# A change to a kernel

A Trainium2 kernel in Tile for eight cores. Each change is traced through the code before it is run; then its result is given, and at the end why.

## The inputs

From the reference program:

~~~python
D_MODEL = 1024
BATCH = 1
SEQ = 512
DEPTH = 1
GRID_W = 64
NA_HEADS = 8
NA_HEAD_DIM = 64
NA_WIDTH = NA_HEADS * NA_HEAD_DIM
NA_WIN_ROWS = 8
NA_WIN_COLS = 16
DIFF_HEADS = 4
DIFF_HEAD_DIM = 64
DIFF_V_DIM = 2 * DIFF_HEAD_DIM
DIFF_QK = DIFF_HEADS * 2 * DIFF_HEAD_DIM
DIFF_WIDTH = DIFF_HEADS * DIFF_V_DIM
MIX_WIDTH = NA_WIDTH + DIFF_WIDTH
IN_WIDTH = 3 * NA_WIDTH + 2 * DIFF_QK + DIFF_WIDTH
IN_SPLITS = (NA_WIDTH, 2 * NA_WIDTH, 3 * NA_WIDTH, 3 * NA_WIDTH + DIFF_QK, 3 * NA_WIDTH + 2 * DIFF_QK)
ATTN_BLOCK = 128
T5_BUCKETS = 32
T5_MAX_DIST = 128
PEER_HEADS = 8
PEER_NKEYS = 128
PEER_N = PEER_NKEYS * PEER_NKEYS
PEER_DKEY = 256
PEER_TOPK = 16
PEER_CHUNK = 128
LN_EPS = 1e-5
DN_ALPHA = (2.0 * DEPTH) ** 0.25
DN_BETA = (8.0 * DEPTH) ** -0.25
NEG_BIG = -1e30
kernel_name = "hybrid_natten_diffattn_peer_encoder"
_drawn_inputs = setup_float32
def setup_float32(seed: int = 0) -> dict:
    key = jax.random.key(0)
    ks = jax.random.split(key, 24)
    nrm = jax.random.normal
    f32 = jnp.float32
    d = D_MODEL
    return {
        "x": nrm(ks[0], (BATCH, SEQ, d), f32),
        "c": nrm(ks[1], (BATCH, d), f32),
        "w_ada": nrm(ks[2], (DEPTH, d, 6 * d), f32) * (0.2 * d ** -0.5),
        "b_ada": nrm(ks[3], (DEPTH, 6 * d), f32) * 0.01,
        "w_in": nrm(ks[4], (DEPTH, d, IN_WIDTH), f32) * d ** -0.5,
        "w_out": nrm(ks[5], (DEPTH, MIX_WIDTH, d), f32) * (MIX_WIDTH ** -0.5 * DN_BETA),
        "na_rpb": nrm(ks[6], (DEPTH, NA_HEADS, 2 * NA_WIN_ROWS - 1, 2 * NA_WIN_COLS - 1), f32) * 0.1,
        "t5_bias": nrm(ks[7], (T5_BUCKETS, DIFF_HEADS), f32) * 0.1,
        "lambda_q1": nrm(ks[8], (DEPTH, DIFF_HEAD_DIM), f32) * 0.1,
        "lambda_k1": nrm(ks[9], (DEPTH, DIFF_HEAD_DIM), f32) * 0.1,
        "lambda_q2": nrm(ks[10], (DEPTH, DIFF_HEAD_DIM), f32) * 0.1,
        "lambda_k2": nrm(ks[11], (DEPTH, DIFF_HEAD_DIM), f32) * 0.1,
        "diff_subln": 1.0 + 0.02 * nrm(ks[12], (DEPTH, DIFF_V_DIM), f32),
        "ln1_g": 1.0 + 0.02 * nrm(ks[13], (DEPTH, d), f32),
        "ln1_b": 0.02 * nrm(ks[14], (DEPTH, d), f32),
        "w_query": nrm(ks[15], (DEPTH, d, PEER_HEADS * PEER_DKEY), f32) * d ** -0.5,
        "sub_keys": nrm(ks[16], (DEPTH, 2, PEER_NKEYS, PEER_DKEY // 2), f32) * (PEER_DKEY // 2) ** -0.5,
        "expert_down": nrm(ks[17], (DEPTH, PEER_N, d), f32) * d ** -0.5,
        "expert_up": nrm(ks[18], (DEPTH, PEER_N, d), f32) * DN_BETA,
        "ln2_g": 1.0 + 0.02 * nrm(ks[19], (DEPTH, d), f32),
        "ln2_b": 0.02 * nrm(ks[20], (DEPTH, d), f32),
    }
def setup_float32(seed=0):
    import zlib
    import numpy as np
    out = dict(_drawn_inputs(seed))
    spreads = {}
    factors = {'na_rpb': 2.71,
     'lambda_k1': 4.971,
     'lambda_q2': 5.427,
     'diff_subln': 2.797,
     'ln2_g': 2.835,
     'ln2_b': 2.949}
    for name, (base, spread) in spreads.items():
        noise = np.random.default_rng([zlib.crc32(name.encode()), seed]).standard_normal(out[name].shape)
        drawn = base * np.exp(spread * noise) if base else spread * noise
        out[name] = __import__('jax').numpy.asarray(drawn.astype(out[name].dtype))
    for name, factor in factors.items():
        out[name] = (out[name] * factor).astype(out[name].dtype)
    return out
def setup_inputs():
    return {k: jnp.asarray(v).astype(jnp.bfloat16) for k, v in setup_float32(0).items()}
~~~

## The kernel

This version passes the check below.

~~~python
import math
import numpy as np
import ml_dtypes
from concourse import mybir
import concourse.bass as bass
BF = mybir.dt.bfloat16
F32 = mybir.dt.float32
I32 = mybir.dt.int32
AF = mybir.ActivationFunctionType
ALU = mybir.AluOpType
AX = mybir.AxisListType
GROUPS = [list(range(8))]
DN_ALPHA = 2.0 ** 0.25
LAMBDA_INIT = 0.8 - 0.6 * math.exp(0.0)
LN_EPS = 1e-5
NEG = -1e30
CAND = [(0, 1, 16), (1, 1, 8), (2, 2, 5), (4, 4, 3), (8, 8, 1)]
NCAND = sum(n * w for _, n, w in CAND)
def input_shard_spec():
    sh = ("core_a", "core_b", "hbm")
    return {
        "c": (None, sh),
        "w_ada": (None, sh, None),
        "expert_down": (None, sh, None),
        "expert_up": (None, sh, None),
    }
def _t5_onehot():
    rel = np.arange(1024) - 511
    n = np.abs(rel)
    large = 8 + sum((n >= b).astype(int) for b in (12, 16, 23, 32, 46, 64, 91))
    bucket = np.where(rel > 0, 16, 0) + np.where(n < 8, n, large)
    return (np.arange(32)[:, None] == bucket[None, :]).astype(ml_dtypes.bfloat16)
def _const_bf():
    ident = np.eye(128)
    c = np.arange(64)
    start = np.clip(c - 8, 0, 48)
    valid = (c[None, :] >= start[:, None]) & (c[None, :] < start[:, None] + 16)
    mask = np.where(valid, 0.0, NEG)
    mask = np.concatenate([mask[::-1], mask[::-1]], 0)
    z = np.zeros((128, 240))
    z[np.arange(128), 112 + np.arange(128) % 16] = 1.0
    i16 = np.broadcast_to(np.repeat(np.arange(16.0), 64), (128, 1024))
    return (np.concatenate([ident, ident[::-1], mask, z], 1).astype(ml_dtypes.bfloat16), i16.astype(ml_dtypes.bfloat16))
def _const_i32():
    p = np.arange(128)
    comb = 0.5 * ((p[:, None] % 64) == (p[None, :] % 64))
    comb16 = 0.125 * ((p[:, None] % 16) == (p[None, :] % 16))
    f = np.concatenate([np.eye(128), comb, comb16], 1).astype(np.float32).view(np.int32)
    rev = np.broadcast_to(127 - np.arange(128), (128, 128))
    code = []
    for a0, n, w in CAND:
        for a in range(a0, a0 + n):
            for b in range(w):
                code.append(255 - (16 * a + b))
    code = np.broadcast_to(np.array(code), (128, NCAND))
    return np.concatenate([f, rev, code], 1).astype(np.int32)
def kernel(tc, ins, outs):
    nc = tc.nc
    V, S, G, T = nc.vector, nc.scalar, nc.gpsimd, nc.tensor
    ET = mybir.EngineType
    cb, c16 = _const_bf()
    d_bf = nc.inline_tensor(cb, name="k_cbf")
    d_i16 = nc.inline_tensor(c16, name="k_i16")
    d_i32 = nc.inline_tensor(_const_i32(), name="k_ci32")
    d_t5 = nc.inline_tensor(_t5_onehot(), name="k_t5")
    tab = np.zeros((8, 2), np.float32)
    for r in range(8):
        tab[r] = (1.0, 0.0) if r % 2 == 0 else (0.0, -1.0)
    d_tab = nc.inline_tensor(tab, name="k_tab")
    s_rpb = nc.dram_tensor("s_rpb", [16, 128], BF, kind="Internal")
    s_t5 = nc.dram_tensor("s_t5", [1, 1024], BF, kind="Internal")
    s_x1 = nc.dram_tensor("s_x1", [64, 1024], F32, kind="Internal")
    s_mod = nc.dram_tensor("s_mod", [48, 128], F32, kind="Internal")
    def after(later, earlier):
        tc.add_manual_dep(later.ins if hasattr(later, "ins") else later,
                          (earlier.ins if hasattr(earlier, "ins") else earlier).name,
                          mybir.DependencyInfo(mybir.DependencyClass.Sync, mybir.DependencyReason.DATA),
                          reason="order of the loads")
    with tc.sbuf_pool(name="big", bufs=1) as BIG, tc.sbuf_pool(name="sm", bufs=1) as P, \
            tc.psum_pool(name="ps", bufs=1) as PS, tc.manual_schedule(engines={ET.SP, ET.DVE, ET.Pool, ET.PE, ET.Activation}):
        KB = 1024
        def psA(dtype=F32, shape=(128, 512)):
            return PS.tile(list(shape), dtype, name="psA", tag="A", bufs=6)
        def psB(dtype=F32, shape=(128, 512)):
            return PS.tile(list(shape), dtype, name="psB", tag="B", bufs=2)
        def at(kb, shape, dtype, name):
            return BIG.tile(shape, dtype, name=name, offset=int(kb * KB))
        x_sb = at(0, [128, 4, 1024], BF, "x_sb")
        xn = at(8, [128, 4, 1024], BF, "xn")
        hT = at(16, [128, 8, 512], BF, "hT")
        wa_a = at(24, [128, 2048], BF, "wa_a")
        wa_b = at(28, [128, 4096], BF, "wa_b")
        win = at(36, [128, 8, 448], BF, "win")
        wout = at(68, [128, 8, 1024], BF, "wout")
        wq = at(84, [128, 8, 2048], BF, "wq")
        dnT = at(116, [128, 8, 2048], BF, "dnT")
        every = at(148, [128, 8, 8, 64], BF, "every")
        up = at(0, [128, 16, 1024], BF, "up")
        act = at(40, [128, 16, 512], BF, "act")
        Gr = [at(kb, [128, 8, 256], BF, f"Gr{q}") for q, kb in enumerate((56, 60, 72, 76))]
        iota = at(32, [128, 128, 16], BF, "iota")
        oA = [at(84 + 4 * q, [128, 128, 16], BF, f"oA{q}") for q in range(4)]
        oB = [at(100 + 4 * q, [128, 128, 16], BF, f"oB{q}") for q in range(4)]
        Gs = [at(156 + 4 * q, [128, 8, 16, 16], BF, f"Gs{q}") for q in range(4)]
        modga = at(112, [128, 8, 16], F32, "modga")
        modgb = at(113, [128, 8, 32], F32, "modgb")
        recvN = at(170, [64, 8, 64], BF, "recvN")
        recvD = at(166, [64, 8, 128], F32, "recvD")
        cbf = P.tile([128, 560], BF, name="cbf")
        NCI = 512 + NCAND
        ci = P.tile([128, NCI], I32, name="ci")
        onehot = at(64, [32, 1024], BF, "onehot")
        c_sb = P.tile([128, 1], BF, name="c_sb")
        pad = P.tile([16, 128], BF, name="pad")
        t5c = P.tile([32, 1], BF, name="t5c")
        half_t = P.tile([128, 8], F32, name="half_t")
        ident, flip, mask = cbf[:, 0:128], cbf[:, 128:256], cbf[:, 256:320]
        zsel = cbf[:, 320:560]
        i16 = at(36, [128, 16, 64], BF, "i16")
        identf = ci[:, 0:128].bitcast(F32)
        comb = ci[:, 128:256].bitcast(F32)
        comb16 = ci[:, 256:384].bitcast(F32)
        rev, code = ci[:, 384:512], ci[:, 512:]
        for n in range(4):
            nc.sync.dma_start(out=x_sb[:, n, :], in_=ins["x"][0].rearrange("(n p) d -> p n d", p=128)[:, n, :])
        nc.scalar.dma_start(out=c_sb[:], in_=ins["c"][:, :].rearrange("o p -> p o"))
        nc.scalar.dma_start(out=onehot[:], in_=d_t5[:, :])
        nc.sync.dma_start(out=wa_a[:], in_=ins["w_ada"][0][:, 0:2048])
        b48 = P.tile([48, 128], BF, name="b48")
        nc.scalar.dma_start(out=b48[:], in_=ins["b_ada"][0].rearrange("(r c) -> r c", c=128))
        pid = nc.partition_id()
        head = pid // 2
        G.memset(pad[:], 0.0)
        nc.gpsimd.dma_start(out=t5c[:], in_=ins["t5_bias"][:, bass.ds(head, 1)])
        nc.gpsimd.dma_start(out=pad[0:15, 48:79], in_=ins["na_rpb"][0].rearrange("h r c -> r h c")[:, bass.ds(pid, 1), :])
        G.memset(half_t[:], -0.5)
        nc.gpsimd.dma_start(out=s_rpb[:, :], in_=pad[:])
        nc.sync.dma_start(out=cbf[:], in_=d_bf[:, :])
        wv = ins["w_in"][0].rearrange("(k p) e -> p k e", p=128)
        win_dma = []
        def load_win(j, base):
            win_dma.append(nc.sync.dma_start(out=win[:, :, 64 * j:64 * j + 64],
                                             in_=wv[:, :, bass.ds(pid * 64 + base, 64)]))
        load_win(1, 1536)
        load_win(3, 2048)
        load_win(0, 0)
        load_win(2, 512)
        for h in range(2):
            win_dma.append(nc.sync.dma_start(out=wa_b[:, 2048 * h:2048 * h + 2048],
                                             in_=ins["w_ada"][0][:, 2048 + 2048 * h:4096 + 2048 * h]))
        load_win(4, 1024)
        win_dma.append(nc.sync.dma_start(out=win[:, :, 320:448], in_=wv[:, :, bass.ds(head * 128 + 2560, 128)]))
        with tc.collective(replica_groups=GROUPS, shared_outs=[modga[:], modgb[:], recvN[:], recvD[:], every[:]], sems=5) as cc:
            mv = P.tile([128, 4, 2], F32, name="mv")
            st = P.tile([128, 4, 2, 6], F32, name="st")
            rstd = P.tile([128, 4], F32, name="rstd")
            def xstats(n):
                for h in range(2):
                    V.bn_stats(st[:, n, h, :], x_sb[:, n, 512 * h:512 * h + 512])
                V.bn_aggr(mv[:, n, :], st[:, n].rearrange("p a b -> p (a b)"))
            xstats(0)
            ex = P.tile([128, 1], F32, name="ex")
            S.activation(ex[:], c_sb[:], AF.Exp, scale=-1.0)
            V.tensor_scalar_add(ex[:], ex[:], 1.0)
            V.reciprocal(ex[:], ex[:])
            V.tensor_mul(ex[:], ex[:], c_sb[:])
            sc = P.tile([128, 2], BF, name="sc")
            V.tensor_copy(sc[:, 0:1], ex[:])
            V.tensor_sub(sc[:, 1:2], ex[:], sc[:, 0:1])
            xstats(1)
            t5r = at(66, [1, 1024], BF, "t5r")
            for h in range(2):
                pp = psA(shape=(1, 512))
                T.matmul(pp[:], t5c[:], onehot[:, 512 * h:512 * h + 512], start=True, stop=True)
                S.copy(t5r[:, 512 * h:512 * h + 512], pp[:])
            nc.scalar.dma_start(out=s_t5[:, :], in_=t5r[:])
            warm = psB()
            def keep_warm(n):
                for _ in range(n):
                    T.matmul(warm[:], x_sb[:, 0, 0:128], x_sb[:, 0, 0:512], start=True, stop=True)
            def gemv(w, n, name):
                mps = psA(shape=(128, n, 2))
                for j in range(n):
                    T.matmul(mps[:, j, :], w[:, 128 * j:128 * j + 128], sc[:], start=(j == 0), stop=(j == n - 1))
                modl = P.tile([128, n], F32, name=name)
                return modl, V.reduce_sum(modl[:], mps[:], axis=AX.X)
            keep_warm(4)
            nb = P.tile([128, 2], F32, name="nb")
            xstats(2)
            V.tensor_scalar_add(rstd[:, 0:2], mv[:, 0:2, 1], LN_EPS)
            G.tensor_tensor(rstd[:, 0:2], rstd[:, 0:2], half_t[:, 0:2], ALU.pow)
            modl_a, _ = gemv(wa_a, 16, "modl_a")
            xstats(3)
            hold = V.tensor_scalar_add(rstd[:, 2:4], mv[:, 2:4, 1], LN_EPS)
            G.tensor_tensor(rstd[:, 2:4], rstd[:, 2:4], half_t[:, 2:4], ALU.pow)
            V.scalar_tensor_tensor(nb[:], mv[:, 0:2, 0], -1.0, rstd[:, 0:2], ALU.mult, ALU.mult)
            for d in win_dma[4:]:
                after(d, hold)
            inc = cc.remote_dma_broadcast_einops(modga[:], modl_a[:], remote_sem=cc.sems[0], repeat="R p f -> S p R f")
            cc.wait_inc(cc.sems[0], inc, acquire=[modga[:]])
            for n in range(2):
                S.activation(xn[:, n, :], x_sb[:, n, :], AF.Identity, scale=rstd[:, n:n + 1], bias=nb[:, n:n + 1])
            for n in range(2, 4):
                V.tensor_scalar(xn[:, n, :], x_sb[:, n, :], mv[:, n, 0:1], rstd[:, n:n + 1], ALU.subtract, ALU.mult)
            mod = P.tile([128, 48], F32, name="mod")
            modp1 = P.tile([128, 48], F32, name="modp1")
            bT = P.tile([128, 48], F32, name="bT")
            pb = psA(BF, (128, 48))
            T.transpose(pb[:], b48[:], ident[0:48, 0:48])
            S.copy(bT[:], pb[:])
            keep_warm(7)
            pts = [psA(BF, (128, 2, 512)) for _ in range(4)]
            for n in (0, 2, 3, 1):
                for dt in range(8):
                    T.transpose(pts[dt // 2][:, dt % 2, 128 * n:128 * n + 128], xn[:, n, 128 * dt:128 * dt + 128], ident)
            V.reduce_sum(mod[:, 0:16], modga[:].rearrange("p r f -> p f r"), axis=AX.X)
            V.tensor_tensor(mod[:, 0:16], mod[:, 0:16], bT[:, 0:16], ALU.add)
            V.tensor_scalar_add(modp1[:, 0:16], mod[:, 0:16], 1.0)
            for dt in range(8):
                pt = pts[dt // 2][:, dt % 2, :]
                if dt not in (2, 3):
                    V.tensor_scalar(hT[:, dt, :], pt, modp1[:, 8 + dt:9 + dt], mod[:, dt:dt + 1], ALU.mult, ALU.add)
                else:
                    S.activation(hT[:, dt, :], pt, AF.Identity, scale=modp1[:, 8 + dt:9 + dt], bias=mod[:, dt:dt + 1])
            TZ = P.tile([128, 896], BF, name="TZ")
            nc.gpsimd.dma_start(out=TZ[:], in_=bass.AP(s_t5, 0, [[1, 128], [1, 896]]))
            BB = P.tile([128, 14, 64], BF, name="BB")
            for h in range(2):
                nc.gpsimd.dma_start(out=BB[64 * h:64 * h + 64], in_=bass.AP(s_rpb, h * 128, [[1, 64], [128, 14], [1, 64]]))
            lams = P.tile([128, 4, 64], BF, name="lams")
            for j, nm in enumerate(("lambda_q1", "lambda_k1", "lambda_q2", "lambda_k2")):
                nc.gpsimd.dma_start(out=lams[:, j, :], in_=ins[nm][0:1, :].broadcast_to([128, 64]))
            tabs = P.tile([128, 2], F32, name="tabs")
            nc.gpsimd.dma_start(out=tabs[:], in_=d_tab[bass.ds(pid, 1), :].broadcast_to([128, 2]))
            sub = P.tile([64, 128], BF, name="sub")
            nc.gpsimd.dma_start(out=sub[:], in_=ins["diff_subln"][0:1, :].broadcast_to([64, 128]))
            subf = P.tile([64, 128], F32, name="subf")
            G.tensor_scalar_mul(subf[:], sub[:], 1.0 - LAMBDA_INIT)
            BBf = BB[:].rearrange("p u c -> p (u c)")
            def bias(m, qt):
                if m == 0:
                    o = 64 * (6 - 2 * qt)
                    return BBf[:, o:o + 512]
                return TZ[:, 128 * (3 - qt):128 * (3 - qt) + 512]
            ednv = ins["expert_down"][0].rearrange("(i p) d -> p i d", p=128)
            wov = ins["w_out"][0].rearrange("(k p) e -> p k e", p=128)
            wqv = ins["w_query"][0].rearrange("(k p) e -> p k e", p=128)
            bulk = list(win_dma)
            def load(out, in_, depth=2):
                i = nc.sync.dma_start(out=out, in_=in_)
                after(i, bulk[-depth])
                bulk.append(i)
            dnr = {}
            def load_dn(g):
                dnr[g] = at((44, 48, 52, 56, 60, 0, 4, 8)[g], [128, 2, 1024], BF, f"dnr{g}")
                load(dnr[g][:], ednv[:, 2 * g:2 * g + 2, :])
            keys = P.tile([128, 2, 128], BF, name="keys")
            rows = {}
            load_dn(0)
            nc.sync.dma_start(out=ci[:], in_=d_i32[:, :])
            for g in range(1, 4):
                load_dn(g)
            for nm in ("ln1_g", "ln1_b"):
                rows[nm] = P.tile([128, 512], BF, name="row_" + nm)
                for hf in range(2):
                    nc.sync.dma_start(out=rows[nm][64 * hf:64 * hf + 64, :],
                                      in_=ins[nm][0:1, 512 * hf:512 * hf + 512].broadcast_to([64, 512]))
            xo = P.tile([128, 512], BF, name="xo")
            xv = ins["x"][0].rearrange("(q r a) d -> r q a d", q=4, r=8)
            for hf in range(2):
                nc.sync.dma_start(out=xo[64 * hf:64 * hf + 64, :], in_=xv[bass.ds(pid, 1), :, :, 512 * hf:512 * hf + 512])
            for h in range(4):
                load(wout[:, 2 * h:2 * h + 2, :], wov[:, 2 * h:2 * h + 2, :])
            load_dn(4)
            load_dn(5)
            for c0 in (0, 1024):
                for h in range(8):
                    load(wq[:, h, c0:c0 + 1024], wqv[:, h, c0:c0 + 1024], depth=3 if c0 == 0 and h < 2 else 4)
                    if c0 == 0 and h == 1:
                        load_dn(6)
                    if c0 == 0 and h == 3:
                        load_dn(7)
                if c0 == 0:
                    nc.sync.dma_start(out=keys[:], in_=ins["sub_keys"][0].rearrange("p n k -> n p k"))
            qk = at(156, [128, 2, 512], BF, "qk")
            vN = P.tile([128, 4, 64], BF, name="vN")
            vD = P.tile([128, 4, 128], BF, name="vD")
            for j in range(2):
                pp = psA()
                for dt in range(8):
                    T.matmul(pp[:], win[:, dt, 128 * j:128 * j + 128], hT[:, dt, :], start=(dt == 0), stop=(dt == 7))
                if j == 0:
                    S.activation(qk[:, j, :], pp[:], AF.Copy, scale=0.125)
                else:
                    V.tensor_copy(qk[:, j, :], pp[:])
            nm = P.tile([128, 8], F32, name="nm")
            rs_ = P.tile([128, 8], F32, name="rs_")
            rl = P.tile([128, 8], F32, name="rl")
            oN = at(171, [128, 4, 64], BF, "oN")
            oD = at(160, [128, 4, 128], F32, "oD")
            tiles = [(1, qt) for qt in range(4)] + [(0, qt) for qt in range(4)]
            pst, ptt = {}, {}
            def att_s(t):
                m, qt = tiles[t]
                sl = slice(64 * m, 64 * m + 64)
                pp = psA()
                T.matmul(pp[:], qk[sl, 0, 128 * qt:128 * qt + 128], qk[sl, 1, :], start=True, stop=False)
                T.matmul(pp[:], flip, bias(m, qt), start=False, stop=True)
                V.reduce_max(nm[:, t:t + 1], pp[:], axis=AX.X, negate=True)
                pst[t] = at(64 + t % 2, [128, 512], BF, f"pS{t}")
                S.activation(pst[t][:], pp[:], AF.Exp, bias=nm[:, t:t + 1], accum_out=rs_[:, t:t + 1])
            def att_t(t):
                pt = psA(BF, (128, 4, 128))
                for kt in range(4):
                    T.transpose(pt[:, kt, :], pst[t][:, 128 * kt:128 * kt + 128], ident)
                ptt[t] = at(66 + t % 2, [128, 4, 128], BF, f"pT{t}")
                V.tensor_copy(ptt[t][:], pt[:])
                V.reciprocal(rl[:, t:t + 1], rs_[:, t:t + 1])
                if tiles[t][0]:
                    V.tensor_scalar_mul(rl[:, t:t + 1], rl[:, t:t + 1], fac[:])
            def att_o(t):
                m, qt = tiles[t]
                w = 128 if m else 64
                v = vD if m else vN
                po = psA(shape=(128, w))
                for kt in range(4):
                    T.matmul(po[:], ptt[t][:, kt, :], v[:, kt, :], start=(kt == 0), stop=(kt == 3))
                S.activation((oD if m else oN)[:, qt, :], po[:], AF.Copy, scale=rl[:, t:t + 1])
            def vproj(n):
                pp = psA(shape=(128, 192))
                for dt in range(8):
                    T.matmul(pp[:], hT[:, dt, 128 * n:128 * n + 128], win[:, dt, 256:448], start=(dt == 0), stop=(dt == 7))
                V.tensor_copy(vN[:, n, :], pp[:, 0:64])
                S.copy(vD[:, n, :], pp[:, 64:192])
            def row_gates():
                pm = psB(shape=(48, 128))
                T.matmul(pm[:], modp1[:], identf, start=True, stop=True)
                mrow = P.tile([48, 128], F32, name="mrow")
                S.copy(mrow[:], pm[:])
                nc.gpsimd.dma_start(out=s_mod[:, :], in_=mrow[:])
            def load_gate_a():
                for hf in range(2):
                    nc.gpsimd.dma_start(out=gate_a[64 * hf:64 * hf + 64, :],
                                        in_=bass.AP(s_mod, 2 * 1024 + 512 * hf, [[0, 64], [1, 512]]))
            def load_gate_f():
                nc.gpsimd.dma_start(out=gate_f[:], in_=bass.AP(s_mod, 5 * 1024, [[128, 8], [0, 16], [1, 128]]))
            gate_a = P.tile([128, 512], F32, name="gate_a")
            gate_f = P.tile([128, 128], F32, name="gate_f")
            def down_t(i, dve=False, ps=psB):
                t = dnr[i // 2]
                pt = ps(BF, (128, 8, 128))
                for dt in range(8):
                    T.transpose(pt[:, dt, :], t[:, i % 2, 128 * dt:128 * dt + 128], ident)
                (V.tensor_copy if dve else S.copy)(dnT[:, :, 128 * i:128 * i + 128], pt[:])
            lp = P.tile([128, 2, 64], F32, name="lp")
            ls = P.tile([128, 2], F32, name="ls")
            le = P.tile([128, 2], F32, name="le")
            lam = P.tile([128, 1], F32, name="lam")
            def lam_a():
                V.tensor_tensor(lp[:, 0, :], lams[:, 0, :], lams[:, 1, :], ALU.mult)
                V.tensor_tensor(lp[:, 1, :], lams[:, 2, :], lams[:, 3, :], ALU.mult)
                V.reduce_sum(ls[:], lp[:], axis=AX.X)
                S.activation(le[:], ls[:], AF.Exp)
            def lam_b():
                V.tensor_sub(lam[:], le[:, 0:1], le[:, 1:2])
                V.tensor_scalar_add(lam[:], lam[:], LAMBDA_INIT)
                V.scalar_tensor_tensor(fac[:], lam[:], tabs[:, 1:2], tabs[:, 0:1], ALU.mult, ALU.add)
            fac = P.tile([128, 1], F32, name="fac")
            od = at(156, [64, 4, 128], F32, "od")
            sq = at(158, [64, 4, 128], F32, "sq")
            ms = P.tile([64, 4], F32, name="ms")
            odn = P.tile([64, 4, 128], BF, name="odn")
            rd = recvD[:].rearrange("p (h m) e -> p h m e", m=2)
            def mod_b():
                modl_b, _ = gemv(wa_b, 32, "modl_b")
                inc = cc.remote_dma_broadcast_einops(modgb[:], modl_b[:], remote_sem=cc.sems[4], repeat="R p f -> S p R f")
                cc.wait_inc(cc.sems[4], inc, acquire=[modgb[:]])
            def mod_c():
                V.reduce_sum(mod[:, 16:48], modgb[:].rearrange("p r f -> p f r"), axis=AX.X)
                V.tensor_tensor(mod[:, 16:48], mod[:, 16:48], bT[:, 16:48], ALU.add)
                V.tensor_scalar_add(modp1[:, 16:48], mod[:, 16:48], 1.0)
            ods = at(162, [64, 4, 128], F32, "ods")
            mod_b()
            for t in range(11):
                if t < 8:
                    att_s(t)
                if t == 0:
                    lam_a()
                if t in (1, 2):
                    vproj(2 * t - 2)
                    vproj(2 * t - 1)
                if t == 2:
                    lam_b()
                    V.tensor_tensor(BB[:], BB[:], mask.unsqueeze(1).broadcast_to([128, 14, 64]), ALU.add)
                if 2 <= t <= 9:
                    att_t(t - 2)
                if t >= 3:
                    att_o(t - 3)
                if t == 6:
                    inc2 = cc.remote_dma_broadcast_einops(recvD[:], oD[:], remote_sem=cc.sems[2],
                                                          rearrange="R (S a) q e -> S (q a) R e", strict_dest=True, sizes={"a": 16})
                    cc.wait_inc(cc.sems[2], inc2, acquire=[recvD[:]])
                    load_gate_a()
                if t == 4:
                    mod_c()
                if t == 5:
                    row_gates()
                if t == 9:
                    V.tensor_tensor(od[:], rd[:, :, 0, :], rd[:, :, 1, :], ALU.add)
                    V.tensor_tensor(sq[:], od[:], od[:], ALU.mult)
                    G.tensor_tensor(ods[:], od[:], subf[:].unsqueeze(1).broadcast_to([64, 4, 128]), ALU.mult)
                    V.reduce_sum(ms[:], sq[:], axis=AX.X)
                    V.tensor_scalar(ms[:], ms[:], 1.0 / 128, LN_EPS, ALU.mult, ALU.add)
                if 3 <= t <= 8:
                    down_t(t - 3, t % 2 == 0)
                if t == 10:
                    inc1 = cc.remote_dma_broadcast_einops(recvN[:], oN[:], remote_sem=cc.sems[1],
                                                          rearrange="R (S a) q e -> S (q a) R e", strict_dest=True, sizes={"a": 16})
                    cc.wait_inc(cc.sems[1], inc1, acquire=[recvN[:]])
            G.tensor_tensor(ms[:], ms[:], half_t[0:64, 0:4], ALU.pow)
            V.tensor_tensor(odn[:], ods[:], ms[:].unsqueeze(2).broadcast_to([64, 4, 128]), ALU.mult)
            G.iota(iota[:], pattern=[[1, 128], [0, 16]], base=0, channel_multiplier=0, allow_small_or_imprecise_dtypes=True)
            load_gate_f()
            for i in range(6, 11):
                down_t(i, False, psB if i < 9 else psA)
            mixT = P.tile([128, 8, 64], BF, name="mixT")
            rNf = recvN[:].rearrange("p r e -> p (r e)")
            for j0 in (4, 0):
                pt = psA(BF, (128, 4, 64))
                for j in range(j0, j0 + 4):
                    src = rNf[:, 128 * j:128 * j + 128] if j < 4 else odn[:, j - 4, :]
                    T.transpose(pt[:, j - j0, :], src, ident[0:64, 0:64])
                V.tensor_copy(mixT[:, j0:j0 + 4, :], pt[:])
            py = psA()
            for dt in (4, 5, 6, 7, 0, 1, 2, 3):
                for hf in range(2):
                    T.matmul(py[64 * hf:64 * hf + 64, :], mixT[:, dt, :], wout[:, dt, 512 * hf:512 * hf + 512],
                             start=(dt == 4), stop=(dt == 3))
            epsr = P.tile([1, 130], F32, name="epsr")
            G.memset(epsr[:, 0:1], 0.0)
            G.memset(epsr[:, 1:2], LN_EPS)
            G.memset(epsr[:, 2:130], 1.0)
            def ln_stats(y, tg, cmat, first, fill=None):
                st_ = P.tile([128, 6], F32, name="st" + tg)
                mv_ = P.tile([128, 2], F32, name="mv" + tg)
                pc = psA(shape=(128, 2))
                T.matmul(pc[:], epsr[:, 2:130], epsr[:, 0:2], start=True, stop=False)
                V.bn_stats(st_[:], y)
                V.bn_aggr(mv_[:], st_[:])
                V.scalar_tensor_tensor(mv_[:, 1:2], mv_[:, 0:1], mv_[:, 0:1], mv_[:, 1:2], ALU.mult, ALU.add)
                if fill is not None:
                    fill()
                T.matmul(pc[:], cmat, mv_[:], start=False, stop=True)
                cm = P.tile([128, 2], F32, name="cm" + tg)
                V.tensor_copy(cm[:], pc[:])
                rs = P.tile([128, 1], F32, name="rs" + tg)
                V.scalar_tensor_tensor(rs[:], cm[:, 0:1], cm[:, 0:1], cm[:, 1:2], ALU.mult, ALU.subtract, reverse1=True)
                G.tensor_tensor(rs[:], rs[:], half_t[:, 0:1], ALU.pow)
                first(cm)
                return cm, rs
            y1 = at(162, [128, 512], F32, "y1")
            V.tensor_tensor(y1[:], py[:], gate_a[:], ALU.mult)
            V.scalar_tensor_tensor(y1[:], xo[:], DN_ALPHA, y1[:], ALU.mult, ALU.add)
            def dummies(n):
                pw = psB()
                for _ in range(n):
                    T.matmul(pw[:], wout[:, 0, 0:128], wout[:, 0, 0:512], start=True, stop=True)
            def fill1():
                down_t(11)
                down_t(12)
                dummies(2)
            def fill2():
                down_t(13)
                down_t(14)
                dummies(4)
            cm, rs = ln_stats(y1[:], "1", comb, lambda cm: V.scalar_tensor_tensor(
                y1[:], y1[:], cm[:, 0:1], rows["ln1_g"][:], ALU.subtract, ALU.mult), fill1)
            x1 = P.tile([128, 512], F32, name="x1")
            V.scalar_tensor_tensor(x1[:], y1[:], rs[:], rows["ln1_b"][:], ALU.mult, ALU.add)
            cm, rs = ln_stats(x1[:], "2", comb, lambda cm: None, fill2)
            xn1 = at(164, [128, 512], F32, "xn1")
            V.tensor_scalar(xn1[:], x1[:], cm[:, 0:1], rs[:], ALU.subtract, ALU.mult)
            keysT = P.tile([128, 2, 128], BF, name="keysT")
            pk = psB(BF, (128, 2, 128))
            for p_ in range(2):
                T.transpose(pk[:, p_, :], keys[:, p_, :], ident)
            S.copy(keysT[:], pk[:])
            down_t(15)
            dummies(1)
            pth = [psA(shape=(128, 2, 128)) for _ in range(2)]
            for b in (0, 2, 1, 3):
                T.transpose(pth[b // 2][:, b % 2, :], xn1[:, 128 * b:128 * b + 128], identf)
            h32 = at(160, [128, 8, 64], F32, "h32")
            hhi = P.tile([128, 8, 64], BF, name="hhi")
            hlo = P.tile([128, 8, 64], BF, name="hlo")
            for out in (hhi, h32):
                for dt in (0, 2, 4, 6, 1, 3, 5, 7):
                    src = pth[dt % 4 // 2][:, dt % 2, 64 * (dt // 4):64 * (dt // 4) + 64]
                    if dt % 4 < 2:
                        V.tensor_scalar(out[:, dt, :], src, modp1[:, 32 + dt:33 + dt], mod[:, 24 + dt:25 + dt], ALU.mult, ALU.add)
                    else:
                        S.activation(out[:, dt, :], src, AF.Identity, scale=modp1[:, 32 + dt:33 + dt], bias=mod[:, 24 + dt:25 + dt])
                if out is hhi:
                    inc3 = cc.remote_dma_broadcast_einops(every[:], hhi[:], remote_sem=cc.sems[3], repeat="R p d t -> S p R d t")
                    cc.wait_inc(cc.sems[3], inc3, acquire=[every[:]])
            V.tensor_sub(hlo[:], h32[:], hhi[:])
        eupv = ins["expert_up"][0].rearrange("(i p) d -> p i d", p=128)
        up_dma = []
        for g in range(8):
            i = nc.sync.dma_start(out=up[:, 2 * g:2 * g + 2, :], in_=eupv[:, 2 * g:2 * g + 2, :])
            after(i, bulk[-2])
            bulk.append(i)
            up_dma.append(i)
            if g == 1:
                nc.sync.dma_start(out=i16[:], in_=d_i16[:, :])
        x1r = P.tile([128, 4, 128], F32, name="x1r")
        for hf in range(2):
            nc.sync.dma_start(out=s_x1[:, 512 * hf:512 * hf + 512], in_=x1[64 * hf:64 * hf + 64, :])
        for q in range(4):
            nc.sync.dma_start(out=x1r[:, q, :], in_=bass.AP(s_x1, 16 * 1024 * q, [[128, 8], [1024, 16], [1, 128]]))
        for nm_ in ("ln2_g", "ln2_b"):
            rows[nm_] = P.tile([128, 128], BF, name="row_" + nm_)
            nc.sync.dma_start(out=rows[nm_][:], in_=bass.AP(ins[nm_].tensor if hasattr(ins[nm_], "tensor") else ins[nm_], 0, [[128, 8], [0, 16], [1, 128]]))
        recvP = [at(116 + 2 * q, [128, 1024], BF, f"recvP{q}") for q in range(4)]
        fin = [at(124 + 2 * q, [128, 1024], BF, f"fin{q}") for q in range(4)]
        with tc.collective(replica_groups=GROUPS, shared_outs=[g[:] for g in Gr], sems=4) as cc2:
            def down(i, mid=None):
                pp = psA()
                for dt in range(8):
                    if dt == 4 and mid is not None:
                        mid()
                    T.matmul(pp[:], dnT[:, dt, 128 * i:128 * i + 128], every[:, :, dt, :], start=(dt == 0), stop=(dt == 7))
                S.activation(act[:, i, :].rearrange("p (q r a) -> p r q a", q=4, r=8), pp[:].rearrange("p (r q a) -> p r q a", r=8, q=4),
                             AF.Gelu)
            qhi = at(80, [128, 16, 64], BF, "qhi")
            qlo = at(82, [128, 16, 64], BF, "qlo")
            sp = at(64, [128, 8, 128], I32, "sp")
            spf = sp[:].bitcast(F32)
            tops = P.tile([128, 8, 16], F32, name="tops")
            pqs = {}
            def query(g, part):
                if part == 0:
                    pqs[g] = psB(shape=(128, 8, 64))
                pq = pqs[g]
                for h8 in range(8):
                    hp = 8 * g + h8
                    for dt in range(8):
                        mi = T.matmul(pq[:, h8, :], wq[:, dt, 128 * hp:128 * hp + 128], (hhi, hlo)[part][:, dt, :],
                                      start=(part == 0 and h8 == 0 and dt == 0), stop=(part == 1 and h8 == 7 and dt == 7))
                if g == 0 and part == 0:
                    after(up_dma[0], mi)
                if part == 1:
                    S.copy(qhi[:, 8 * g:8 * g + 8, :], pq[:])
                    V.tensor_tensor(qlo[:, 8 * g:8 * g + 8, :], pq[:], qhi[:, 8 * g:8 * g + 8, :], ALU.subtract)
            def scores(g):
                pS = psA(shape=(128, 4, 128))
                for hq2 in range(2):
                    for p_ in range(2):
                        for par in range(2):
                            hp = ((2 * g + hq2) * 2 + par) * 2 + p_
                            o = pS[64 * par:64 * par + 64, hq2 * 2 + p_, :]
                            T.matmul(o, qhi[:, hp, :], keysT[:, p_, :], start=True, stop=False)
                            T.matmul(o, qlo[:, hp, :], keysT[:, p_, :], start=False, stop=True)
                V.scalar_tensor_tensor(sp[:, 4 * g:4 * g + 4, :], pS[:].bitcast(I32), -128,
                                       rev.unsqueeze(1).broadcast_to([128, 4, 128]),
                                       ALU.bitwise_and, ALU.bitwise_or)
            def top16(g):
                for j in range(4 * g, 4 * g + 4):
                    V.max(tops[:, j, 0:8], spf[:, j, :])
                    V.match_replace(spf[:, j, :], tops[:, j, 0:8], spf[:, j, :], -3.0e38)
                    V.max(tops[:, j, 8:16], spf[:, j, :])
            query(0, 0)
            query(0, 1)
            query(1, 0)
            scores(0)
            top16(0)
            query(1, 1)
            down(0)
            scores(1)
            top16(1)
            down(1)
            down(2)
            topi = tops[:].bitcast(I32)
            idi = P.tile([128, 8, 16], I32, name="idi")
            V.tensor_scalar(idi[:], topi, 127, 127, ALU.bitwise_and, ALU.bitwise_xor)
            idf = P.tile([128, 4, 2, 16], BF, name="idf")
            V.tensor_copy(idf[:], idi[:].rearrange("p (h q) k -> p h q k", q=2))
            tv = tops[:].rearrange("p (h q) k -> p h q k", q=2)
            cand = P.tile([128, 4, NCAND], F32, name="cand")
            pos = 0
            for a0, n, w in CAND:
                o = cand[:, :, pos:pos + n * w].rearrange("p h (a b) -> p h a b", a=n)
                V.tensor_tensor(o, tv[:, :, 0, a0:a0 + n].unsqueeze(3).broadcast_to([128, 4, n, w]),
                                tv[:, :, 1, 0:w].unsqueeze(2).broadcast_to([128, 4, n, w]), ALU.add)
                pos += n * w
            cci = cand[:].bitcast(I32)
            V.scalar_tensor_tensor(cci, cci, -256, code.unsqueeze(1).broadcast_to([128, 4, NCAND]),
                                   ALU.bitwise_and, ALU.bitwise_or)
            best = P.tile([128, 4, 16], F32, name="best")
            for j in range(4):
                V.max(best[:, j, 0:8], cand[:, j, :])
                V.match_replace(cand[:, j, :], best[:, j, 0:8], cand[:, j, :], -3.0e38)
                V.max(best[:, j, 8:16], cand[:, j, :])
            cdi = P.tile([128, 2, 64], I32, name="cdi")
            bi = best[:].bitcast(I32).rearrange("p h k -> p (h k)")
            V.tensor_scalar(cdi[:, 0, :], bi, 255, 255, ALU.bitwise_and, ALU.bitwise_xor)
            V.tensor_scalar(cdi[:, 1, :], cdi[:, 0, :], 15, None, ALU.bitwise_and)
            V.tensor_scalar(cdi[:, 0, :], cdi[:, 0, :], 4, None, ALU.logical_shift_right)
            cdf = P.tile([128, 2, 64], BF, name="cdf")
            V.tensor_copy(cdf[:], cdi[:])
            ge = P.tile([128, 4, 16], F32, name="ge")
            V.tensor_tensor(ge[:], best[:], best[:, :, 0:1].broadcast_to([128, 4, 16]), ALU.subtract)
            ijg = P.tile([128, 3, 64], BF, name="ijg")
            eqs = [at(68 + 2 * s_, [128, 16, 64], BF, f"eq{s_}") for s_ in range(2)]
            with nc.allow_low_precision(reason="integers up to 127 with one non-zero term per sum"):
                for s_ in range(2):
                    V.tensor_tensor(eqs[s_][:], cdf[:, s_, :].unsqueeze(1).broadcast_to([128, 16, 64]), i16[:], ALU.is_equal)
                    ev = eqs[s_][:].rearrange("p a (h k) -> p h a k", h=4)
                    (V if s_ else G).tensor_tensor(ev, ev, idf[:, :, s_, :].unsqueeze(3).broadcast_to([128, 4, 16, 16]), ALU.mult)
                for s_ in (1, 0):
                    e = eqs[s_]
                    for w in (8, 4, 2):
                        V.tensor_tensor(e[:, 0:w], e[:, 0:w], e[:, w:2 * w], ALU.add)
                    V.tensor_tensor(ijg[:, s_, :], e[:, 0], e[:, 1], ALU.add)
                down(3)
                down(4)
                down(5)
                S.activation(ge[:], ge[:], AF.Exp)
                gs = P.tile([128, 4], F32, name="gs")
                V.reduce_sum(gs[:], ge[:], axis=AX.X)
                V.reciprocal(gs[:], gs[:])
                V.tensor_tensor(ijg[:, 2, :].rearrange("p (h k) -> p h k", h=4), ge[:],
                                gs[:].unsqueeze(2).broadcast_to([128, 4, 16]), ALU.mult)
            ent = P.tile([128, 3, 64], BF, name="ent")
            def entries():
                pe_ = psA(shape=(128, 3, 64))
                for par in range(2):
                    sl = slice(64 * par, 64 * par + 64)
                    for s_ in range(3):
                        T.matmul(pe_[sl, s_, :], ijg[sl, s_, :], ident[sl, sl], start=True, stop=True)
                V.tensor_copy(ent[:], pe_[:])
            def onehots(q):
                def eb(s_):
                    return ent[:, s_, 16 * q:16 * q + 16].unsqueeze(1).broadcast_to([128, 128, 16])
                V.tensor_tensor(oB[q][:], iota[:], eb(1), ALU.is_equal)
                V.tensor_tensor(oA[q][:], iota[:], eb(0), ALU.is_equal)
                V.tensor_tensor(oA[q][:], oA[q][:], eb(2), ALU.mult)
            def gates(g4):
                q, t4 = g4 // 4, g4 % 4
                pg = psB(shape=(128, 4, 128))
                for t in range(4):
                    T.matmul(pg[:, t, :], oB[q][:, :, 4 * t4 + t], oA[q][:, :, 4 * t4 + t], start=True, stop=True)
                S.copy(Gs[q][:].rearrange("p s i t -> p t (s i)")[:, 4 * t4:4 * t4 + 4, :], pg[:])
                if t4 == 3:
                    inc = cc2.remote_dma_broadcast_einops(Gr[q][:], Gs[q][:].rearrange("p s i t -> p s (i t)"),
                                                          remote_sem=cc2.sems[q], rearrange="R p S f -> S p R f")
                    cc2.wait_inc(cc2.sems[q], inc, acquire=[Gr[q][:]])
            nxt = 0
            for i in range(6, 16):
                mid = None
                if i in (12, 14):
                    mid = lambda: gates(nxt)
                down(i, mid)
                nxt += mid is not None
                if i == 7:
                    entries()
                    for q in range(4):
                        onehots(q)
                if i >= 9:
                    for _ in range(2):
                        gates(nxt)
                        nxt += 1
        with tc.collective(replica_groups=GROUPS, shared_outs=[t[:] for t in recvP + fin], sems=9) as cc:
            actv = act[:].rearrange("p i (q r a) -> p i q r a", q=4, r=8)
            part, fst, outd = {}, {}, {}
            def weigh(q):
                grv = Gr[q][:].rearrange("p r (i a) -> p i r a", i=16)
                for i in range(0, 16, 4):
                    a = actv[:, i:i + 4, q]
                    V.tensor_tensor(a, a, grv[:, i:i + 4], ALU.mult)
            def upp(q, hooks):
                cols = [(0, 512), (512, 1024)] if q < 3 else [(0, 512), (512, 768), (768, 1024)]
                pu = [psA(shape=(128, b - a)) for a, b in cols]
                if q < 3:
                    steps = [(i, hf) for i in range(16) for hf in range(2)]
                else:
                    steps = [(i, hf) for hf in range(3) for i in range(16)]
                for n, (i, hf) in enumerate(steps):
                    T.matmul(pu[hf][:], act[:, i, 128 * q:128 * q + 128], up[:, i, cols[hf][0]:cols[hf][1]], start=(i == 0), stop=(i == 15))
                    if n in hooks:
                        hooks[n]()
                part[q] = at(132 + 2 * q, [128, 1024], BF, f"part{q}")
                if q < 3:
                    V.tensor_copy(part[q][:, 0:512], pu[0][:])
                    S.copy(part[q][:, 512:1024], pu[1][:])
                else:
                    S.copy(part[q][:, 0:512], pu[0][:])
                    V.tensor_copy(part[q][:, 512:768], pu[1][:])
                    inc = cc.remote_dma_broadcast_einops(recvP[q][:, 0:768], part[q][:, 0:768], remote_sem=cc.sems[8],
                                                         rearrange="R (S a) c -> S (R a) c", sizes={"a": 16})
                    cc.wait_inc(cc.sems[8], inc, acquire=[recvP[q][:, 0:768]])
                    V.tensor_copy(part[q][:, 768:1024], pu[2][:])
                    inc = cc.remote_dma_broadcast_einops(recvP[q][:, 768:1024], part[q][:, 768:1024], remote_sem=cc.sems[q],
                                                         rearrange="R (S a) c -> S (R a) c", sizes={"a": 16})
                    cc.wait_inc(cc.sems[q], inc, acquire=[recvP[q][:, 768:1024]])
                    return
                inc = cc.remote_dma_broadcast_einops(recvP[q][:], part[q][:], remote_sem=cc.sems[q],
                                                     rearrange="R (S a) c -> S (R a) c", sizes={"a": 16})
                cc.wait_inc(cc.sems[q], inc, acquire=[recvP[q][:]])
            def final_a(q):
                pf = psB(shape=(128, 128))
                for g in range(8):
                    T.matmul(pf[:], zsel[:, 112 - 16 * g:240 - 16 * g], recvP[q][:, 128 * g:128 * g + 128],
                             start=(g == 0), stop=(g == 7))
                y2 = P.tile([128, 128], F32, name="y2", bufs=2)
                yi = V.tensor_tensor(y2[:], pf[:], gate_f[:], ALU.mult)
                if q == 3:
                    after(outd[2], yi)
                V.scalar_tensor_tensor(y2[:], x1r[:, q, :], DN_ALPHA, y2[:], ALU.mult, ALU.add)
                fst[q] = y2
            def final_b(q):
                y2 = fst[q]
                cm, rs = ln_stats(y2[:], f"f{q}", comb16, lambda cm: V.scalar_tensor_tensor(
                    y2[:], y2[:], cm[:, 0:1], rows["ln2_g"][:], ALU.subtract, ALU.mult))
                of = P.tile([128, 128], BF, name="of", bufs=2)
                V.scalar_tensor_tensor(of[:], y2[:], rs[:], rows["ln2_b"][:], ALU.mult, ALU.add)
                inc = cc.remote_dma_broadcast_einops(fin[q][:].rearrange("p (g c) -> p g c", g=8), of[:], remote_sem=cc.sems[4 + q],
                                                     repeat="R (g a) c -> S (R a) g c", sizes={"a": 16})
                cc.wait_inc(cc.sems[4 + q], inc, acquire=[fin[q][:]])
                outd[q] = nc.sync.dma_start(out=outs[0][0][128 * q:128 * q + 128, :], in_=fin[q][:])
            weigh(0)
            for q in range(4):
                hooks = {}
                if q > 0:
                    hooks = {11: (lambda q=q: final_a(q - 1)), 22: (lambda q=q: final_b(q - 1))}
                if q < 3:
                    hooks[7] = lambda q=q: weigh(q + 1)
                upp(q, hooks)
            final_a(3)
            final_b(3)
~~~

## The check

Each version is built for the chip and then run in the instruction-level simulator with its race detector on. The run must end, and the outputs must be finite and agree with the reference within bounds. A version can fail by a data race, a semaphore race, a deadlock, NaN or inf, wrong values, a read of memory that it has not written, or a refusal by the build. The simulator fills memory that was never written with NaN and refuses most reads of bytes that still belong to an earlier tile. Tile gives a tile its slot at its first write; tiles of one tag take their slots in the order in which the code first writes them, while other ready work may be reordered; a deadlock over slots is found when the kernel is built.

## Change 1, to the kernel above

~~~diff
--- before.py
+++ after.py
@@ -216,9 +216,10 @@
             V.reduce_sum(mod[:, 0:16], modga[:].rearrange("p r f -> p f r"), axis=AX.X)
             V.tensor_tensor(mod[:, 0:16], mod[:, 0:16], bT[:, 0:16], ALU.add)
             V.tensor_scalar_add(modp1[:, 0:16], mod[:, 0:16], 1.0)
-            for dt in range(8):
+            ORDER = (0, 4, 1, 5, 2, 6, 3, 7)
+            for dt in ORDER:
                 pt = pts[dt // 2][:, dt % 2, :]
-                if dt not in (2, 3):
+                if dt not in (4, 5, 6):
                     V.tensor_scalar(hT[:, dt, :], pt, modp1[:, 8 + dt:9 + dt], mod[:, dt:dt + 1], ALU.mult, ALU.add)
                 else:
                     S.activation(hT[:, dt, :], pt, AF.Identity, scale=modp1[:, 8 + dt:9 + dt], bias=mod[:, dt:dt + 1])
@@ -257,7 +258,6 @@
             keys = P.tile([128, 2, 128], BF, name="keys")
             rows = {}
             load_dn(0)
-            nc.sync.dma_start(out=ci[:], in_=d_i32[:, :])
             for g in range(1, 4):
                 load_dn(g)
             for nm in ("ln1_g", "ln1_b"):
@@ -285,14 +285,12 @@
             qk = at(156, [128, 2, 512], BF, "qk")
             vN = P.tile([128, 4, 64], BF, name="vN")
             vD = P.tile([128, 4, 128], BF, name="vD")
-            for j in range(2):
-                pp = psA()
-                for dt in range(8):
-                    T.matmul(pp[:], win[:, dt, 128 * j:128 * j + 128], hT[:, dt, :], start=(dt == 0), stop=(dt == 7))
-                if j == 0:
-                    S.activation(qk[:, j, :], pp[:], AF.Copy, scale=0.125)
-                else:
-                    V.tensor_copy(qk[:, j, :], pp[:])
+            pqk = [psA(), psA()]
+            for dt in ORDER:
+                for j in range(2):
+                    T.matmul(pqk[j][:], win[:, dt, 128 * j:128 * j + 128], hT[:, dt, :], start=(dt == 0), stop=(dt == 7))
+            S.activation(qk[:, 0, :], pqk[0][:], AF.Copy, scale=0.125)
+            V.tensor_copy(qk[:, 1, :], pqk[1][:])
             nm = P.tile([128, 8], F32, name="nm")
             rs_ = P.tile([128, 8], F32, name="rs_")
             rl = P.tile([128, 8], F32, name="rl")
@@ -411,8 +409,8 @@
                     G.tensor_tensor(ods[:], od[:], subf[:].unsqueeze(1).broadcast_to([64, 4, 128]), ALU.mult)
                     V.reduce_sum(ms[:], sq[:], axis=AX.X)
                     V.tensor_scalar(ms[:], ms[:], 1.0 / 128, LN_EPS, ALU.mult, ALU.add)
-                if 3 <= t <= 8:
-                    down_t(t - 3, t % 2 == 0)
+                if t in (4, 6, 8):
+                    down_t(t // 2 - 2)
                 if t == 10:
                     inc1 = cc.remote_dma_broadcast_einops(recvN[:], oN[:], remote_sem=cc.sems[1],
                                                           rearrange="R (S a) q e -> S (q a) R e", strict_dest=True, sizes={"a": 16})
@@ -421,8 +419,8 @@
             V.tensor_tensor(odn[:], ods[:], ms[:].unsqueeze(2).broadcast_to([64, 4, 128]), ALU.mult)
             G.iota(iota[:], pattern=[[1, 128], [0, 16]], base=0, channel_multiplier=0, allow_small_or_imprecise_dtypes=True)
             load_gate_f()
-            for i in range(6, 11):
-                down_t(i, False, psB if i < 9 else psA)
+            for i in range(3, 8):
+                down_t(i, False, psB if i < 6 else psA)
             mixT = P.tile([128, 8, 64], BF, name="mixT")
             rNf = recvN[:].rearrange("p r e -> p (r e)")
             for j0 in (4, 0):
@@ -466,13 +464,12 @@
                 for _ in range(n):
                     T.matmul(pw[:], wout[:, 0, 0:128], wout[:, 0, 0:512], start=True, stop=True)
             def fill1():
-                down_t(11)
-                down_t(12)
-                dummies(2)
+                down_t(8)
+                down_t(9)
+                down_t(10)
             def fill2():
-                down_t(13)
-                down_t(14)
-                dummies(4)
+                for i in range(11, 15):
+                    down_t(i)
             cm, rs = ln_stats(y1[:], "1", comb, lambda cm: V.scalar_tensor_tensor(
                 y1[:], y1[:], cm[:, 0:1], rows["ln1_g"][:], ALU.subtract, ALU.mult), fill1)
             x1 = P.tile([128, 512], F32, name="x1")
@@ -486,7 +483,7 @@
                 T.transpose(pk[:, p_, :], keys[:, p_, :], ident)
             S.copy(keysT[:], pk[:])
             down_t(15)
-            dummies(1)
+            dummies(3)
             pth = [psA(shape=(128, 2, 128)) for _ in range(2)]
             for b in (0, 2, 1, 3):
                 T.transpose(pth[b // 2][:, b % 2, :], xn1[:, 128 * b:128 * b + 128], identf)
@@ -504,6 +501,7 @@
                     inc3 = cc.remote_dma_broadcast_einops(every[:], hhi[:], remote_sem=cc.sems[3], repeat="R p d t -> S p R d t")
                     cc.wait_inc(cc.sems[3], inc3, acquire=[every[:]])
             V.tensor_sub(hlo[:], h32[:], hhi[:])
+        nc.sync.dma_start(out=ci[:], in_=d_i32[:, :])
         eupv = ins["expert_up"][0].rearrange("(i p) d -> p i d", p=128)
         up_dma = []
         for g in range(8):
~~~

### Trace

1. The diff, hunk by hunk.
 - hT loop: visiting order becomes `ORDER = (0, 4, 1, 5, 2, 6, 3, 7)`; slices 4, 5, 6 go to the scalar engine in place of 2, 3. Touches `pts` (tag A) and `hT`.
 - `nc.sync.dma_start(out=ci[:], in_=d_i32[:, :])` leaves its place after `load_dn(0)`.
 - q/k projection: two tag-A tiles open together, the `dt` loop outside and `j` inside.
 - Attention loop: `down_t` only at t = 4, 6, 8.
 - After the loop: `down_t` for 3..7, the last two from tag A.
 - `fill1`: 8, 9, 10; `fill2`: 11..14; dummies dropped there.
 - `dummies(1)` becomes `dummies(3)`.
 - The `ci` load returns after the first `with tc.collective` body, before the `up` loads.

2. hT loop. ORDER holds each of 0..7 once, so all of `hT[:, dt, :]` is written. First trip dt=0: `pts[0][:, 0]`, vector engine. Second dt=4: `pts[2][:, 0]`, scalar engine. Last dt=7: `pts[3][:, 1]`, vector engine. Could two engines read one bank together? Each `pts` tile is 2 x 512 x 2 bytes = 2 KiB, one bank. Bank of `pts[2]` has slices 4 and 5, both scalar; `pts[0]` and `pts[1]` are vector only; `pts[3]` has 6 (scalar) and 7 (vector). The Trainium skill says two engines on one bank and quadrant collide even on reads. Both accesses are on one tile, and Tile tracks dependencies by bank between engines within a tensor, so 7 is ordered after 6. Operands `modp1[:, 8+dt]` and `mod[:, dt]` are written by the three vector instructions just above. Closed.

3. q/k projection. Is the accumulation group framed properly when ORDER is not 0..7 by count? `start=(dt == 0)` falls on the first trip and `stop=(dt == 7)` on the last, since ORDER begins with 0 and ends with 7. Each `pqk[j]` is 512 fp32 columns, one bank of its own. The Trainium skill states that `first_mm` clears a bank's bits per quadrant, and two groups interleaved in one bank and quadrant, both with `first_mm`, would break each other; here they are in separate banks, so interleaving is harmless.

4. Slots of tag A (6). First writes in order: two t5 tiles, `mps`, `pb`, four `pts`, two `pqk`: ten. The four `pts` follow t5, t5, `mps`, `pb` on six slots. The two `pqk` need slots of `mps` and `pb`, or whichever is free. `mps` is freed by the reduce into `modl_a`, `pb` by `S.copy(bT[:], pb[:])`; both precede and neither waits on `hT` or `pqk`. The next tile, `mods` for `modl_b` in `mod_b()`, needs a `pts` slot, freed by hT evacuations that need no later matmul. No cycle appears.

5. `down_t` coverage. t = 4, 6, 8 gives `t // 2 - 2` = 0, 1, 2. Then 3..7, then 8, 9, 10, then 11..14, then 15: sixteen slices, each once, written before the first `down(0)`. Each reads `dnr[i // 2]`, whose load stands earlier in the code. Can a later read of `dnr` block a load that it depends on? `dnr` offsets 44, 48, 52, 56, 60, 0, 4, 8 KiB are each used by one group; nothing among the `wout`, `wq` loads overlaps them: `wout` is 68 to 84, `wq` 84 to 116. `up` at 0 to 32 overlaps groups 5 to 7 and comes later in code, so it waits for readers 10 to 15. `pS` tiles at 64, 65 and `pT` at 66, 67 do not touch 44 to 64. `iota` is 32 to 36, `win` is 36 to 43. Closed.

6. The fill routines. Between the `pc` start matmul and the closing one, `fill1` issues transposes into tag-B tiles. The two B slots alternate, each freed by `S.copy` into `dnT`, not depending on `pc`. For i = 6, 7 with tag A: two slots out of six while `ptt` sources are gone. The `dummies(3)` tile is written and never read, which is what a single write of a B tile already means for slot release. Closed.

7. The `ci` load. Who writes `ci` before its first read? Only one line in the printed code writes it: `nc.sync.dma_start(out=ci[:], in_=d_i32[:, :])`, now after `V.tensor_sub(hlo[:], h32[:], hhi[:])`. Readers are views: `identf = ci[:, 0:128].bitcast(F32)`, `comb = ci[:, 128:256]`, `comb16`, `rev`, `code`.
 - `row_gates()` at t == 5: `T.matmul(pm[:], modp1[:], identf, start=True, stop=True)`.
 - `ln_stats(y1[:], "1", comb, ...)` and `"2"`: `T.matmul(pc[:], cmat, mv_[:], start=False, stop=True)`.
 - `T.transpose(pth[b // 2][:, b % 2, :], xn1[...], identf)`.
 All of them are inside the first collective block, textually before the load. `rev`, `code` and `comb16` are used in later blocks, after it.

8. Could the scheduler place the load first all the same? Dependencies come from the order of accesses: a write after a read makes the DMA wait for the matmul, not the reverse. The tensor and SP engines are in `tc.manual_schedule(engines={...})`, and no `after` call links the `ci` load to `row_gates`. So the matmul at t == 5 has no writer to wait for. If the DMA did wait, it would wait for those reads. The finding is that `row_gates` reads 128 columns of `ci` which no instruction has written.

9. What shows first? `ci` is a tile of pool `P`, allocated by the tile call, with its slot given at the first write. At `row_gates` the tile has had no write, so the read is of a tile without written contents. Whether the builder stops at the read, or the simulator runs it on NaN-filled bytes, is not settled by any printed line; either is a read of unwritten memory, and NaN through `mrow`, `s_mod` and `gate_a` into `y1` would only follow it. A deadlock, with the load behind the reads and the reads waiting for a slot, is a smaller possibility.

10. Ranking. Steps 2 to 6 close. Step 7's fault is certain on every schedule, since the only write is ordered after the readers by their own order in code. The forecast is that the version fails by a read of `ci` in `row_gates` before anything has been written to it.

Verdict before the run: it reads memory that it has not written, or goes out of bounds (chance of passing: 3 in 100).

### Result

The version read memory that it had not written, or went out of bounds.

~~~text
concourse.bass_interp.WorkerFailure: Worker process crashed during simulation: 1 (exit code 1), 7 (exit code 1)
Worker 1 raised RuntimeError: Attempt to read data for sbuf tensor ci_139 (id: 40) accessed memory that's uninitialized
(The other workers' errors are in this exception's `raised`, and on stderr.)
~~~

## Trying a fix

Step 7 names this fault. Worker 1's message is about `ci_139`, the tile `ci`; it does not name the reader, but `row_gates` is the first one in the code. A repair must write `ci` before t == 5; after the `xo` loads still defers it past `load_dn(3)`.

~~~diff
--- before.py
+++ after.py
@@ -270,4 +270,5 @@
             for hf in range(2):
                 nc.sync.dma_start(out=xo[64 * hf:64 * hf + 64, :], in_=xv[bass.ds(pid, 1), :, :, 512 * hf:512 * hf + 512])
+            nc.sync.dma_start(out=ci[:], in_=d_i32[:, :])
             for h in range(4):
                 load(wout[:, 2 * h:2 * h + 2, :], wov[:, 2 * h:2 * h + 2, :])
@@ -502,5 +503,4 @@
                     cc.wait_inc(cc.sems[3], inc3, acquire=[every[:]])
             V.tensor_sub(hlo[:], h32[:], hhi[:])
-        nc.sync.dma_start(out=ci[:], in_=d_i32[:, :])
         eupv = ins["expert_up"][0].rearrange("(i p) d -> p i d", p=128)
         up_dma = []
~~~

The load now precedes every view of `ci` in the code, so `row_gates`, both `ln_stats` calls and the `identf` transposes wait for it. It has its own bytes in pool `P`, so no space total changes. The loads ahead of it in the SP order need nothing that `ci` feeds, so no cycle arises. The remaining risk is a second fault in the regrouped `down_t` calls or the interleaved projection, which steps 3 to 6 found sound. Chance of passing: 91 in 100.

The patched version passed the check.

One sentence of the try is loose: the views of `ci`, such as `identf`, are cut ahead of the load in the code, and what the load now precedes is every read through them. The run confirms that writing `ci` ahead of its readers cures the fault and that no second fault hid behind it; the patched version was not run on a chip. It gives up the change's deferral of the load past the first collective block and keeps only a short one, behind `load_dn(3)`, the `ln1` rows and `xo`. The original place after `load_dn(0)` would also put the write first.

## Why change 1 failed

The deciding rule comes from the code and the language: dependencies follow trace order, so a later DMA may wait for earlier reads, but those earlier reads do not wait for it.

A chip would be harmed too (not run): the gates would be formed with whatever bytes lay there in place of the identity. In the original kernel the same readers were protected by the load standing after `load_dn(0)`.

The trace in hindsight. Steps 7 and 8 decided it, and they hold.

Step 4 is false in a name: "`mods` for `modl_b`"; `gemv` calls that tile `mps`. Its count of ten tag-A tiles is right.

Step 9's open doubts are settled: the build produced a program, the simulator refused the read itself, and no deadlock came first. Which instruction read first stays likely, not named. The pass of the patched version, which keeps the other hunks, agrees with steps 2 to 6 finding no fault in them.

To carry over. When a load of a constants tile is moved later, list every view cut from the tile, such as `identf` and `comb`, and check that the load still precedes the first use of each view in code order.
